# A change to a kernel

A Trainium2 kernel in raw Bass for eight cores. Each change is traced through the code before it is run; then its result is given, and at the end why.

## The inputs

From the reference program:

~~~python
D_MODEL = 2048
BATCH = 1
SEQ = 256
DEPTH = 1
D_MIX = D_MODEL
D_CONV = D_MIX // 2
CONV_GROUPS = 16
CONV_WIDTH = 3
D_MLSTM = D_MIX - D_CONV
MLSTM_HEADS = 4
MLSTM_HEAD_DIM = D_MLSTM // MLSTM_HEADS
MLSTM_CHUNK = 64
N_KEYS = 128
N_EXPERTS = N_KEYS * N_KEYS
PEER_HEADS = 8
PEER_TOPK = 16
D_KEY = 256
PEER_BLOCK = 128
EPS = 1e-6
D_IN_PROJ = 3 * D_CONV + 4 * D_MLSTM + 2 * MLSTM_HEADS
kernel_name = "hymba_conv_mlstm_peer_layer"
_drawn_inputs = setup_inputs
def setup_inputs(seed: int = 0) -> dict:
    key = jax.random.key(seed)
    ks = jax.random.split(key, 16)
    f32 = jnp.float32
    nrm = lambda k, shape, s: jax.random.normal(k, shape, f32) * s
    x = jax.random.normal(ks[0], (BATCH, SEQ, D_MODEL), f32)
    norm_mix_g = 1.0 + nrm(ks[1], (DEPTH, D_MODEL), 0.02)
    w_in = nrm(ks[2], (DEPTH, D_MODEL, D_IN_PROJ), D_MODEL ** -0.5)
    b_igate = nrm(ks[3], (DEPTH, MLSTM_HEADS), 0.1)
    b_fgate = jnp.linspace(3.0, 6.0, MLSTM_HEADS, dtype=f32)[None, :] + nrm(ks[4], (DEPTH, MLSTM_HEADS), 0.1)
    conv_w = nrm(ks[5], (DEPTH, CONV_WIDTH, D_CONV), CONV_WIDTH ** -0.5)
    mlstm_norm_g = 1.0 + nrm(ks[6], (DEPTH, D_MLSTM), 0.02)
    w_out = nrm(ks[7], (DEPTH, D_MIX, D_MODEL), D_MIX ** -0.5)
    norm_ffn_g = 1.0 + nrm(ks[8], (DEPTH, D_MODEL), 0.02)
    w_query = nrm(ks[9], (DEPTH, D_MODEL, PEER_HEADS * D_KEY), D_MODEL ** -0.5)
    sub_keys_1 = nrm(ks[10], (DEPTH, N_KEYS, D_KEY // 2), (D_KEY // 2) ** -0.5)
    sub_keys_2 = nrm(ks[11], (DEPTH, N_KEYS, D_KEY // 2), (D_KEY // 2) ** -0.5)
    expert_u = nrm(ks[12], (DEPTH, N_EXPERTS, D_MODEL), D_MODEL ** -0.5)
    expert_v = nrm(ks[13], (DEPTH, N_EXPERTS, D_MODEL), PEER_HEADS ** -0.5)
    norm_final_g = 1.0 + nrm(ks[14], (D_MODEL,), 0.02)
    return {"x": x, "norm_mix_g": norm_mix_g, "w_in": w_in, "b_igate": b_igate,
            "b_fgate": b_fgate, "conv_w": conv_w, "mlstm_norm_g": mlstm_norm_g,
            "w_out": w_out, "norm_ffn_g": norm_ffn_g, "w_query": w_query,
            "sub_keys_1": sub_keys_1, "sub_keys_2": sub_keys_2, "expert_u": expert_u,
            "expert_v": expert_v, "norm_final_g": norm_final_g}
def setup_inputs(seed=0):
    import zlib
    import numpy as np
    out = dict(_drawn_inputs(seed))
    spreads = {}
    factors = {'b_igate': 200.0, 'mlstm_norm_g': 11.384, 'norm_final_g': 21.516, 'norm_ffn_g': 11.915}
    for name, (base, spread) in spreads.items():
        noise = np.random.default_rng([zlib.crc32(name.encode()), seed]).standard_normal(out[name].shape)
        drawn = base * np.exp(spread * noise) if base else spread * noise
        out[name] = __import__('jax').numpy.asarray(drawn.astype(out[name].dtype))
    for name, factor in factors.items():
        out[name] = (out[name] * factor).astype(out[name].dtype)
    return out
~~~

## The kernel

This version passes the check below. Parts that the changes do not touch are left out, as marked.

~~~python
from contextlib import ExitStack
import concourse.bass as bass
from concourse import mybir
ALU = mybir.AluOpType
ACT = mybir.ActivationFunctionType
AX_X = mybir.AxisListType.X
F32 = mybir.dt.float32
U32 = mybir.dt.uint32
P = 128
CORES = 8
EPS = 1e-6
LOWEST = -3.4028234663852886e38
FAR = 1e30
EXP_FLOOR = -200.0
T, D = 256, 2048
OWN = T // CORES
C = D // P
UC = C // 2
NH, DH = 4, 256
DC, DM = 1024, 1024
NK, DK = 128, 128
PH, TOPK = 8, 16
HALF = TOPK // 2
BLOCK = D // 4
UW = 2048
MATRICES = (("q", 8), ("k", 8), ("cx", 8), ("cc", 8), ("v", 8), ("cb", 8), ("o", 8), ("out", 16),
            ("query0", 8), ("query1", 8))
FIRST = {}
WEIGHT_TILES = 0
for _name, _n in MATRICES:
    FIRST[_name] = WEIGHT_TILES
    WEIGHT_TILES += _n
SLOTS = 16
SMALL = {}
SMALL_W = 0
for _name, _n in (("g_mix", C), ("gate_w", C * 2 * NH), ("b_i", 1), ("b_f", 1), ("start", 1), ("causal", OWN),
                  ("same_token", P), ("taps", 3 * DC // P), ("g_ml", DM // P), ("keys", 2 * NK)):
    SMALL[_name] = slice(SMALL_W, SMALL_W + _n)
    SMALL_W += _n
def hybrid_layer(nc, x, small, gains, weights, expert_u, expert_v, out):
    with ExitStack() as ctx:
        def sb(name, shape, dt=F32):
            return ctx.enter_context(nc.sbuf_tensor(name, shape, dt))
        def sem(name):
            return ctx.enter_context(nc.semaphore(name))
        ring = sb("ring", [P, SLOTS, UW])
        x_nat = sb("x_nat", [P, 2, D])
        xnT = sb("xnT", [P, C, T])
        work = sb("work", [P, 2 * D])
        gate_w = work[:, :].rearrange("p (g k m) -> p g k m", g=2, m=P)
        G = work[:, 0:D]
        GT = work[:, D:2 * D].rearrange("p (k m) -> p k m", m=P)
        sxT = sb("sxT", [P, C, P])
        smalls = sb("smalls", [P, SMALL_W])
        gain_rows = sxT[:, :, :].rearrange("p k m -> p (k m)")[0:4, 0:2 * BLOCK + P]
        g_ffn, g_final = sb("g_ffn", [P, BLOCK]), sb("g_final", [P, BLOCK])
        x_own = sb("x_own", [P, BLOCK])
        ident = sb("ident", [P, P])[:, :]
        place = sb("place", [P, T])
        part = lambda name: smalls[:, SMALL[name]]
        same_token, iota16 = part("same_token"), place[:, 0:TOPK]
        g_mix, start, causal = part("g_mix"), part("start"), part("causal")
        taps = part("taps").rearrange("p (w m) -> p w m", w=3)
        g_ml = part("g_ml").rearrange("p (c h) -> p c h", h=NH)
        keys = part("keys").rearrange("p (s n) -> p s n", s=2)
        rows = sb("rows", [P, 7, T])
        Z, E, LF, F_SUM, A, ONES, VALID = (rows[:, i, :] for i in range(7))
        SEEN_BIAS = rows[:, 3, :]
        q_sb = sb("q_sb", [P, T])
        qT = sb("qT", [P, 2, P])
        sw = sb("sw", [P, T])
        swT = sb("swT", [P, 2, P])
        mixT = sb("mixT", [P, C, OWN])
        x1, xn2, u_nat = G[:, 0:BLOCK], G[:, BLOCK:2 * BLOCK], G[:, 3 * BLOCK:4 * BLOCK]
        xn2T = G[:, 2 * BLOCK:3 * BLOCK].rearrange("p (c m) -> p c m", m=P)
        mixer = work[:, D:2 * D].rearrange("p (i n) -> p i n", n=T)
        by_channel = lambda ap: ap.rearrange("p (m t) -> p m t", m=DC // P)
        uT = by_channel(work[:, D:D + 2 * T])
        conv_y, conv_t = by_channel(mixer[:, 2, :]), by_channel(mixer[:, 3, :])
        cb_sb, h_sb, sig_o = (mixer[:, i, :] for i in range(4, 7))
        stat = sb("stat", [P, 32])
        col = lambda i, n=1: stat[:, i:i + n]
        X_SQ, X_MS, X_ROOT, X_INV, X_TMP = (col(2 * i, 2) for i in range(5))
        M_MAX, F_OWN, M_T, LIMIT, NQ, DEN = (col(10 + i) for i in range(6))
        SQ, MS, ROOT, INV, TMP, WARM, EPS_COL = (col(16 + i) for i in range(7))
        area = x_nat[:, :, :].rearrange("p a d -> p (a d)")
        taken = [0]
        def after_window(words):
            taken[0] += words
            assert taken[0] <= 2 * D
            return area[:, taken[0] - words:taken[0]]
        pairs = lambda n: after_window(2 * n).rearrange("p (s n) -> p s n", s=2)
        scores, left = pairs(NK), pairs(T)
        cand = after_window(T)
        top_v, top_i, top_f = pairs(TOPK), pairs(TOPK).bitcast(U32), pairs(TOPK)
        best_v, best_i = after_window(TOPK), after_window(TOPK).bitcast(U32)
        half_i, half_f, found = pairs(TOPK).bitcast(U32), pairs(TOPK), pairs(TOPK)
        match = after_window(2 * TOPK * TOPK).rearrange("p (s k a) -> p s k a", s=2, a=TOPK)
        idx_f = after_window(TOPK)
        gate, dots, acts = pairs(TOPK), pairs(TOPK), pairs(TOPK)
        total = after_window(2)
        spread = after_window(2 * TOPK * OWN).rearrange("p (g k t) -> p g k t", g=2, t=OWN)
        idx = sb("idx", [P, 2, TOPK], U32)
        ps = ctx.enter_context(nc.psum_tensor("ps", [P, 8, 512], F32))
        flat = ps[:, :, :].rearrange("p b n -> p (b n)")
        chunks = flat.rearrange("p (k t) -> p k t", t=T)
        x_rep = flat[:, 0:D]
        gathered = [sem(f"gathered{s}") for s in range(SLOTS)]
        landed = [sem(f"landed{s}") for s in range(SLOTS)]
        x_landed = [sem(f"x_landed{a}") for a in range(2)]
        small_landed, gains_landed, out_stored = sem("small_landed"), sem("gains_landed"), sem("out_stored")
        constants, own_taken, own_copied = sem("constants"), sem("own_taken"), sem("own_copied")
        gains_spread, gains_copied = sem("gains_spread"), sem("gains_copied")
        tile_used, dotted, summed = sem("tile_used"), sem("dotted"), sem("summed")
        dve_step, warm = sem("dve_step"), sem("warm")
        x_squared, x_mean, x_root, x_inv, xs_dve, xs_act = (
            sem("x_squared"), sem("x_mean"), sem("x_root"), sem("x_inv"), sem("xs_dve"), sem("xs_act"))
        x_turned, xnT_dve, xnT_act = sem("x_turned"), sem("xnT_dve"), sem("xnT_act")
        gate_w_ready, gates_done, gate_act, gate_dve = (
            sem("gate_w_ready"), sem("gates_done"), sem("gate_act"), sem("gate_dve"))
        q_copied, q_turned, qT_ready = sem("q_copied"), sem("q_turned"), sem("qT_ready")
        G_copied, G_turned, GT_ready, S_done, sw_ready, sw_turned, swT_ready = (
            sem("G_copied"), sem("G_turned"), sem("GT_ready"), sem("S_done"), sem("sw_ready"),
            sem("sw_turned"), sem("swT_ready"))
        sx_done, sxT_ready, h_ready, h_squared, h_mean, h_root = (
            sem("sx_done"), sem("sxT_ready"), sem("h_ready"), sem("h_squared"), sem("h_mean"),
            sem("h_root"))
        cx_copied, u_ready, u_turned, uT_ready = (
            sem("cx_copied"), sem("u_ready"), sem("u_turned"), sem("uT_ready"))
        cb_copied, cb_turned, conv_ready = (
            sem("cb_copied"), sem("cb_turned"), sem("conv_ready"))
        o_ready, ml_ready, ml_turned, mix_ready = (
            sem("o_ready"), sem("ml_ready"), sem("ml_turned"), sem("mix_ready"))
        x1_ready, squared, sum_done, root_done, xn2_ready, xn2_turned, xn2T_ready, rep_done = (
            sem("x1_ready"), sem("squared"), sem("sum_done"), sem("root_done"),
            sem("xn2_ready"), sem("xn2_turned"), sem("xn2T_ready"), sem("rep_done"))
        s_done, s_copied, soft_in, soft_out, idx_ready, acts_ready, spread_ready = (
            sem("s_done"), sem("s_copied"), sem("soft_in"), sem("soft_out"), sem("idx_ready"), sem("acts_ready"),
            sem("spread_ready"))
        out_ready = sem("out_ready")
        def slot(n):
            return n % SLOTS
        def wait_landed(eng, n):
            if n < WEIGHT_TILES:
                eng.wait_ge(landed[slot(n)], 16 * (n // SLOTS + 1))
            else:
                eng.wait_ge(gathered[slot(n)], 16 * ((n - WEIGHT_TILES) // SLOTS + 1))
        def u_tile(g, k):
            return WEIGHT_TILES + 2 * TOPK * g + k
        def v_tile(g, k):
            return u_tile(g, k) + TOPK
        def last_of(name):
            return FIRST[name] + dict(MATRICES)[name]
        def free_slot(eng, n):
            before = n - SLOTS
            if before < 0:
                return
            if before < WEIGHT_TILES:
                eng.wait_ge(tile_used, before + 1)
                return
            g, k = divmod(before - WEIGHT_TILES, 2 * TOPK)
            if k < TOPK:
                eng.wait_ge(dotted, g * TOPK + k + 1)
            else:
                eng.wait_ge(summed, g * TOPK + k - TOPK + 1)
        with nc.Block() as block:
            @block.sync
            def _(sp):
                for a in range(2):
                    sp.dma_start(x_nat[:, a, :], x[a * P:(a + 1) * P, :]).then_inc(x_landed[a], 16)
                for n in range(WEIGHT_TILES):
                    free_slot(sp, n)
                    sp.dma_start(ring[:, slot(n), :], weights[n]).then_inc(landed[slot(n)], 16)
                sp.wait_ge(out_ready, 1)
                sp.dma_start(out, x1).then_inc(out_stored, 16)
                sp.wait_ge(out_stored, 16)
            @block.gpsimd
            def _(pool):
                pool.memset(ident, 0.0).then_inc(constants, 1)
                pool.iota(place[:, :], [[1, T]], base=0, channel_multiplier=0,
                          allow_small_or_imprecise_dtypes=True).then_inc(constants, 1)
                pool.wait_ge(constants, 2)
                pool.affine_select(out=ident, in_=ident, compare_op=ALU.not_equal, fill=1.0, base=0,
                                   pattern=[[-1, P]], channel_multiplier=1).then_inc(constants, 1)
                pool.wait_ge(small_landed, 16)
                for g in range(2):
                    src = part("gate_w").rearrange("p (k n) -> p k n", k=C)[:, :, g * NH:(g + 1) * NH]
                    nc.gpsimd.tensor_copy(gate_w[:, g, :, :].rearrange("p k (h t) -> p k h t", h=NH),
                                          src.unsqueeze(3).broadcast_to([P, C, NH, OWN])).then_inc(gate_w_ready, 1)
                for g in range(2):
                    for table, tile in ((expert_u, u_tile), (expert_v, v_tile)):
                        for k in range(TOPK):
                            if tile is u_tile and k % HALF == 0:
                                pool.wait_ge(idx_ready, 2 * g + k // HALF + 1)
                            n = tile(g, k)
                            free_slot(pool, n)
                            pool.indirect_dma_start(
                                ring[:, slot(n), :], None, table,
                                bass.IndirectOffsetOnAxis(ap=idx[:, g, k:k + 1], axis=0))\
                                .then_inc(gathered[slot(n)], 16)
            @block.tensor
            def _(pe):
                def weight_tile(n):
                    wait_landed(pe, n)
                    return ring[:, slot(n), :]
                def project(name, lhs, groups, bank):
                    rows_of, width = P // groups, 1024 // groups
                    for i in range(8):
                        w = weight_tile(FIRST[name] + i)
                        for kk in range(2):
                            k = 2 * i + kk
                            for g in range(groups):
                                last = nc.tensor.matmul(
                                    ps[g * rows_of:(g + 1) * rows_of, bank, 0:width], lhs(k, g),
                                    w[:, kk * 1024 + g * width:kk * 1024 + (g + 1) * width],
                                    start=k == 0, stop=k == C - 1)
                        last.then_inc(tile_used, 1)
                own = lambda k, g: xnT[:, k, T - OWN:T]
                own_and_before = lambda k, g: xnT[:, k, T - 64:T]
                pe.wait_ge(constants, 3)
                pe.wait_ge(x_landed[1], 16)
                for b in range(4):
                    last = nc.tensor.matmul(ps[b * OWN:(b + 1) * OWN, 7, :], ident[:, P - OWN:P],
                                            x_nat[:, 1, b * BLOCK:(b + 1) * BLOCK], start=True, stop=True)
# ... lines 225 to 234 left out
                for g in range(2):
                    for k in range(C):
                        if g == 0 and k % 2 == 0:
                            pe.wait_ge((xnT_dve, xnT_act)[k // 2 % 2], k // 4 * 2 + 2)
                        last = nc.tensor.matmul(ps[:, 0, g * T:(g + 1) * T], gate_w[:, g, k, :], xnT[:, k, :],
                                                start=k == 0, stop=k == C - 1)
                    last.then_inc(gates_done, 1)
# ... lines 242 to 251 left out
                def turn_G(j):
                    pe.wait_ge(G_copied, j + 1)
                    if j >= 2:
                        pe.wait_ge(GT_ready, j - 1)
                    for c in range(4):
                        last = nc.tensor.transpose(ps[:, 2 + j % 2, c * P:(c + 1) * P],
                                                   G[:, j * BLOCK + c * P:j * BLOCK + (c + 1) * P], ident)
                    last.then_inc(G_turned, 1)
# ... lines 260 to 317 left out
                def sum_blocks(r):
                    pe.wait_ge(squared, r + 1)
                    nc.tensor.matmul(ps[:, 5, 0:1], same_token, SQ, start=True, stop=True).then_inc(sum_done, 1)
# ... lines 321 to 330 left out
                for g in range(2):
# ... lines 332 to 338 left out
                    for s in range(2):
                        last = nc.tensor.matmul(ps[:, 7 - g, s * NK:(s + 1) * NK], qT[:, s, :], keys[:, s, :],
                                                start=True, stop=True)
                    last.then_inc(s_done, 1)
                nc.tensor.matmul(ps[:, 4, :], ident, x1, start=True, stop=False, skip_group_check=True)
                for g in range(2):
                    pe.wait_ge(spread_ready, g + 1)
                    for k in range(TOPK):
                        v = weight_tile(v_tile(g, k))
                        for b in range(4):
                            last = nc.tensor.matmul(ps[b * OWN:(b + 1) * OWN, 4, :], spread[:, g, k, :],
                                                    v[:, b * BLOCK:(b + 1) * BLOCK], start=False,
                                                    stop=g == 1 and k == TOPK - 1, skip_group_check=True)
                        last.then_inc(summed, 1)
                sum_blocks(1)
            @block.scalar
            def _(act):
# ... lines 356 to 359 left out
                for a in range(2):
                    act.wait_ge(x_landed[a], 16)
                    nc.scalar.activation(xnT[:, a * UC:(a + 1) * UC, :].rearrange("p k t -> p (k t)"), x_nat[:, a, :], ACT.Square,
                                         accum_out=X_SQ[:, a:a + 1]).then_inc(x_squared, 1)
                act.wait_ge(x_mean, 1)
# ... lines 365 to 369 left out
                for k in range(C):
                    if k // 2 % 2 == 1:
                        act.wait_ge(x_turned, k // 2 + 1)
                        nc.scalar.activation(xnT[:, k, :], chunks[:, k, :], ACT.Copy, scale=g_mix[:, k:k + 1])\
                            .then_inc(xnT_act, 1)
                act.wait_ge(gate_dve, 1)
                nc.scalar.activation(E, E, ACT.Exp, scale=-1.0).then_inc(gate_act, 1)
                act.wait_ge(gate_dve, 2)
                nc.scalar.activation(E, E, ACT.Ln).then_inc(gate_act, 1)
                act.wait_ge(gate_dve, 3)
                nc.scalar.activation(LIMIT, M_T, ACT.Exp, scale=-1.0).then_inc(gate_act, 1)
                nc.scalar.activation(E, A, ACT.Exp).then_inc(gate_act, 1)
                act.wait_ge(gains_spread, 1)
                for i, g in enumerate((g_ffn, g_final)):
# ... lines 384 to 397 left out
                                     ps[:, 2, :].rearrange("p (c b t) -> p c b t", c=4, b=2), ACT.Copy)\
                    .then_inc(uT_ready, 1)
                act.wait_ge(h_ready, 1)
                nc.scalar.activation(q_sb[:, :], h_sb, ACT.Square, accum_out=SQ).then_inc(h_squared, 1)
                act.wait_ge(h_mean, 1)
                nc.scalar.activation(ROOT, MS, ACT.Sqrt).then_inc(h_root, 1)
                act.wait_ge(tile_used, last_of("cb"))
                nc.scalar.activation(cb_sb, ps[:, 1, 0:T], ACT.Copy).then_inc(cb_copied, 1)
                act.wait_ge(tile_used, last_of("o"))
                nc.scalar.activation(sig_o, ps[:, 3, 0:DH], ACT.Sigmoid).then_inc(o_ready, 1)
                act.wait_ge(o_ready, 1)
                nc.scalar.activation(WARM, WARM, ACT.Sqrt)
                def root_of_mean(r):
                    act.wait_ge(sum_done, r + 1)
                    nc.scalar.activation(ROOT, ps[:, 5, 0:1], ACT.Sqrt, scale=1.0 / D, bias=EPS_COL).then_inc(root_done, 1)
                act.wait_ge(x1_ready, 1)
                nc.scalar.activation(xn2, x1, ACT.Square, accum_out=SQ).then_inc(squared, 1)
                root_of_mean(0)
                for g in range(2):
                    act.wait_ge(tile_used, last_of(f"query{g}"))
                    nc.scalar.activation(q_sb[:, :], ps[:, 4 + g, 0:T], ACT.Copy).then_inc(q_copied, 1)
                    act.wait_ge(s_done, g + 1)
                    nc.scalar.activation(scores[:, :, :].rearrange("p s n -> p (s n)"), ps[:, 7 - g, 0:2 * NK], ACT.Copy)\
                        .then_inc(s_copied, 1)
                    if g == 0:
                        act.wait_ge(soft_in, 1)
                        nc.scalar.activation(gate[:, 0, :], gate[:, 0, :], ACT.Exp).then_inc(soft_out, 1)
                for g in range(2):
                    if g:
                        act.wait_ge(soft_in, 2)
                        nc.scalar.activation(gate[:, 1, :], gate[:, 1, :], ACT.Exp).then_inc(soft_out, 1)
                    act.wait_ge(dotted, TOPK * (g + 1))
                    nc.scalar.activation(acts[:, g, :], dots[:, g, :], ACT.Gelu).then_inc(acts_ready, 1)
                nc.scalar.activation(WARM, WARM, ACT.Sqrt)
                act.wait_ge(summed, 2 * TOPK)
                nc.scalar.activation(xn2, ps[:, 4, :], ACT.Square, accum_out=SQ).then_inc(squared, 1)
                root_of_mean(1)
            @block.vector
            def _(dve):
                steps = [0]
                def chain(ins):
                    steps[0] += 1
                    ins.then_inc(dve_step, 1)
                    dve.wait_ge(dve_step, steps[0])
                def inverse_root(ms, root, inv, tmp):
                    chain(nc.vector.reciprocal(inv, root))
                    chain(nc.vector.scalar_tensor_tensor(out=tmp, in0=inv, scalar=-0.5, in1=inv, op0=ALU.mult, op1=ALU.mult))
                    chain(nc.vector.tensor_tensor(tmp, tmp, ms, ALU.mult))
                    chain(nc.vector.scalar_tensor_tensor(out=inv, in0=tmp, scalar=1.5, in1=inv, op0=ALU.add, op1=ALU.mult))
                nc.vector.memset(WARM, 1.0).then_inc(warm, 1)
                nc.vector.memset(EPS_COL, EPS)
                chain(nc.vector.memset(ONES, 1.0))
                dve.wait_ge(own_taken, 1)
                nc.vector.tensor_copy(x_own[:, :], ps[:, 7, :]).then_inc(own_copied, 1)
                dve.wait_ge(x_squared, 2)
                nc.vector.tensor_scalar(X_MS, X_SQ, 1.0 / D, EPS, ALU.mult, ALU.add).then_inc(x_mean, 1)
                dve.wait_ge(x_mean, 1)
                dve.wait_ge(x_root, 1)
                inverse_root(X_MS, X_ROOT, X_INV, X_TMP)
                nc.vector.engine_nop().then_inc(x_inv, 1)
                nc.vector.tensor_scalar(x_nat[:, 0, :], x_nat[:, 0, :], X_INV[:, 0:1], None, ALU.mult).then_inc(xs_dve, 1)
                dve.wait_ge(small_landed, 16)
                for k in range(C):
                    if k // 2 % 2 == 0:
                        dve.wait_ge(x_turned, k // 2 + 1)
                        nc.vector.tensor_scalar(xnT[:, k, :], chunks[:, k, :], g_mix[:, k:k + 1], None, ALU.mult)\
                            .then_inc(xnT_dve, 1)
                dve.wait_ge(constants, 2)
                chain(nc.vector.tensor_scalar(VALID, place[:, :], start, None, ALU.is_ge))
                chain(nc.vector.tensor_copy(SEEN_BIAS, VALID))
                chain(nc.vector.tensor_tensor(SEEN_BIAS[:, T - OWN:T], SEEN_BIAS[:, T - OWN:T], causal, ALU.mult))
                chain(nc.vector.tensor_scalar(SEEN_BIAS, SEEN_BIAS, 1.0, FAR, ALU.subtract, ALU.mult))
                dve.wait_ge(gates_done, 2)
                chain(nc.vector.tensor_scalar(Z, ps[:, 0, T:2 * T], part("b_f"), None, ALU.add))
                nc.vector.scalar_tensor_tensor(out=E, in0=Z, scalar=-1.0, in1=Z, op0=ALU.mult, op1=ALU.max)\
                    .then_inc(gate_dve, 1)
                chain(nc.vector.scalar_tensor_tensor(out=A, in0=ps[:, 0, 0:T], scalar=part("b_i"), in1=SEEN_BIAS,
                                                     op0=ALU.add, op1=ALU.add))
                dve.wait_ge(gate_act, 1)
                nc.vector.tensor_scalar(E, E, 1.0, None, ALU.add).then_inc(gate_dve, 1)
                dve.wait_ge(gate_act, 2)
                chain(nc.vector.scalar_tensor_tensor(out=LF, in0=Z, scalar=0.0, in1=E, op0=ALU.min, op1=ALU.subtract))
                chain(nc.vector.tensor_tensor(LF, LF, VALID, ALU.mult))
                chain(nc.vector.tensor_tensor_scan(F_SUM, ONES, LF, 0.0, ALU.mult, ALU.add))
                chain(nc.vector.tensor_tensor(A, A, F_SUM, ALU.subtract))
                chain(nc.vector.tensor_reduce(M_MAX, A, AX_X, ALU.max))
                chain(nc.vector.tensor_scalar(M_MAX, M_MAX, 0.0, None, ALU.max))
                chain(nc.vector.tensor_tensor(Z[:, 0:OWN], F_SUM[:, T - OWN:T], same_token[:, 0:OWN], ALU.mult))
                chain(nc.vector.tensor_reduce(F_OWN, Z[:, 0:OWN], AX_X, ALU.add))
                chain(nc.vector.tensor_tensor(M_T, F_OWN, M_MAX, ALU.add))
                nc.vector.tensor_scalar(A, A, M_MAX, EXP_FLOOR, ALU.subtract, ALU.max).then_inc(gate_dve, 1)
                dve.wait_ge(q_turned, 1)
# ... lines 490 to 497 left out
                dve.wait_ge(sw_ready, 1)
                chain(nc.vector.tensor_reduce(NQ, sw[:, :], AX_X, ALU.add))
                chain(nc.vector.scalar_tensor_tensor(out=DEN, in0=NQ, scalar=-1.0, in1=NQ, op0=ALU.mult, op1=ALU.max))
                chain(nc.vector.tensor_tensor(DEN, DEN, LIMIT, ALU.max))
# ... lines 502 to 510 left out
                def tap(w, dst):
                    return nc.vector.tensor_tensor(dst, uT[:, :, 30 + w:30 + w + OWN],
                                                   taps[:, w, :].unsqueeze(2).broadcast_to([P, 8, OWN]), ALU.mult)
# ... lines 514 to 518 left out
                dve.wait_ge(tile_used, last_of("v"))
                nc.vector.tensor_scalar(h_sb, ps[:, 0, 0:DH], DEN, None, ALU.mult).then_inc(h_ready, 1)
                dve.wait_ge(h_squared, 1)
                nc.vector.tensor_scalar(MS, SQ, 1.0 / DH, EPS, ALU.mult, ALU.add).then_inc(h_mean, 1)
                dve.wait_ge(h_mean, 1)
                dve.wait_ge(h_root, 1)
# ... lines 525 to 537 left out
                def inverse_root_of_mean(r):
                    dve.wait_ge(root_done, r + 1)
                    chain(nc.vector.tensor_scalar(MS, ps[:, 5, 0:1], 1.0 / D, EPS, ALU.mult, ALU.add))
                    chain(nc.vector.reciprocal(INV, ROOT))
                    chain(nc.vector.scalar_tensor_tensor(out=TMP, in0=INV, scalar=MS, in1=INV, op0=ALU.mult, op1=ALU.mult))
                    chain(nc.vector.tensor_scalar(TMP, TMP, -0.5, 1.5, ALU.mult, ALU.add))
                dve.wait_ge(tile_used, last_of("out"))
                nc.vector.tensor_tensor(x1, ps[:, 4, :], x_own[:, :], ALU.add).then_inc(x1_ready, 1)
                dve.wait_ge(squared, 1)
                dve.wait_ge(gains_copied, 2)
# ... lines 548 to 552 left out
                def top8(groups):
                    for src, values, places, _ in groups:
                        last = nc.vector.max(values[:, 0:HALF], src)
                    chain(last)
                    for src, values, places, _ in groups:
                        last = nc.vector.max_index(places[:, 0:HALF], values[:, 0:HALF], src)
                    return last
                def next8(groups):
                    for src, values, _, spare in groups:
                        last = nc.vector.match_replace(spare, values[:, 0:HALF], src, LOWEST)
                    chain(last)
                    for _, values, _, spare in groups:
                        last = nc.vector.max(values[:, HALF:], spare)
                    chain(last)
                    for _, values, places, spare in groups:
                        last = nc.vector.max_index(places[:, HALF:], values[:, HALF:], spare)
                    return last
                def experts_of(g, i):
                    ks = slice(i * HALF, (i + 1) * HALF)
                    spots = [P, 2, HALF, TOPK]
                    nc.vector.tensor_scalar(half_i[:, 0, ks], best_i[:, ks], 4, None, ALU.logical_shift_right)
                    chain(nc.vector.tensor_scalar(half_i[:, 1, ks], best_i[:, ks], 15, None, ALU.bitwise_and))
                    chain(nc.vector.tensor_copy(half_f[:, :, ks], half_i[:, :, ks]))
                    chain(nc.vector.tensor_tensor(match[:, :, ks, :], half_f[:, :, ks].unsqueeze(3).broadcast_to(spots),
                                                  iota16.unsqueeze(1).unsqueeze(1).broadcast_to(spots), ALU.is_equal))
                    chain(nc.vector.tensor_tensor(match[:, :, ks, :], match[:, :, ks, :],
                                                  top_f.unsqueeze(2).broadcast_to(spots), ALU.mult))
                    chain(nc.vector.tensor_reduce(found[:, :, ks], match[:, :, ks, :], AX_X, ALU.add))
                    chain(nc.vector.scalar_tensor_tensor(out=idx_f[:, ks], in0=found[:, 0, ks], scalar=float(NK),
                                                         in1=found[:, 1, ks], op0=ALU.mult, op1=ALU.add))
                    nc.vector.tensor_copy(idx[:, g, ks], idx_f[:, ks]).then_inc(idx_ready, 1)
                def query_turned(g):
                    dve.wait_ge(q_turned, g + 2)
                    nc.vector.tensor_copy(qT[:, :, :].rearrange("p c m -> p (c m)"), ps[:, 4 + g, T:2 * T])\
                        .then_inc(qT_ready, 1)
                def choose(g):
                    dve.wait_ge(s_copied, g + 1)
                    by_key = [(scores[:, s, :], top_v[:, s, :], top_i[:, s, :], left[:, s, 0:NK]) for s in range(2)]
                    chain(top8(by_key))
                    chain(next8(by_key))
                    chain(nc.vector.tensor_tensor(cand.rearrange("p (a b) -> p a b", b=TOPK),
                                                  top_v[:, 0, :].unsqueeze(2).broadcast_to([P, TOPK, TOPK]),
                                                  top_v[:, 1, :].unsqueeze(1).broadcast_to([P, TOPK, TOPK]), ALU.add))
                    nc.vector.tensor_copy(top_f, top_i)
                    by_pair = [(cand, best_v, best_i, left[:, 0, :])]
                    chain(top8(by_pair))
                    experts_of(g, 0)
                    chain(next8(by_pair))
                    experts_of(g, 1)
                    nc.vector.tensor_scalar(gate[:, g, :], best_v[:, :], best_v[:, 0:1], None, ALU.subtract)\
                        .then_inc(soft_in, 1)
                    dve.wait_ge(soft_out, g + 1)
                    chain(nc.vector.tensor_reduce(total[:, g:g + 1], gate[:, g, :], AX_X, ALU.add))
                    chain(nc.vector.reciprocal(total[:, g:g + 1], total[:, g:g + 1]))
                    chain(nc.vector.tensor_scalar(gate[:, g, :], gate[:, g, :], total[:, g:g + 1], None, ALU.mult))
                def dot(g, k):
                    n = u_tile(g, k)
                    wait_landed(dve, n)
                    u = ring[:, slot(n), :]
                    nc.vector.scalar_tensor_tensor(out=u, in0=u, scalar=1.0, in1=x_rep, op0=ALU.mult, op1=ALU.mult,
                                                   accum_out=dots[:, g, k:k + 1]).then_inc(dotted, 1)
                def weigh(g):
                    dve.wait_ge(acts_ready, g + 1)
                    chain(nc.vector.tensor_tensor(acts[:, g, :], acts[:, g, :], gate[:, g, :], ALU.mult))
                    nc.vector.tensor_tensor(spread[:, g, :, :], acts[:, g, :].unsqueeze(2).broadcast_to([P, TOPK, OWN]),
                                            same_token[:, 0:OWN].unsqueeze(1).broadcast_to([P, TOPK, OWN]), ALU.mult)\
                        .then_inc(spread_ready, 1)
                query_turned(0)
                choose(0)
                query_turned(1)
                dve.wait_ge(rep_done, 1)
                for k in range(TOPK):
                    dot(0, k)
                weigh(0)
                choose(1)
                for k in range(TOPK):
                    dot(1, k)
                weigh(1)
                dve.wait_ge(squared, 2)
                chain(nc.vector.tensor_tensor(x1, ps[:, 4, :], g_final[:, :], ALU.mult))
                inverse_root_of_mean(1)
                nc.vector.tensor_scalar(x1, x1, INV, TMP, ALU.mult, ALU.mult).then_inc(out_ready, 1)
def build_program():
    nc = bass.Bass("TRN2", target_bir_lowering=False)
    dram = lambda name, shape, kind="ExternalInput": nc.dram_tensor(name, shape, F32, kind=kind).ap()
    hybrid_layer(nc, dram("x_window", (T, D)), dram("small", (P, SMALL_W)), dram("gains", (4, 2 * BLOCK + P)),
                 dram("weights", (WEIGHT_TILES, P, UW)), dram("expert_u", (NK * NK, D)), dram("expert_v", (NK * NK, D)),
                 dram("out", (P, BLOCK), "ExternalOutput"))
    return nc
def kernel(x, norm_mix_g, w_in, b_igate, b_fgate, conv_w, mlstm_norm_g, w_out, norm_ffn_g, w_query, sub_keys_1,
           sub_keys_2, expert_u, expert_v, norm_final_g):
    import numpy as np
    from concourse.bass_utils import run_bass_kernel_spmd
    arr = lambda a: np.asarray(a)
    x, w_in, w_out, w_query = arr(x)[0], arr(w_in)[0], arr(w_out)[0], arr(w_query)[0]
    def two_chunks(w):
        return w.reshape(8, 2, P, 1024).transpose(0, 2, 1, 3).reshape(8, P, UW)
    cols = lambda c0: w_in[:, c0:c0 + 1024]
    k_T = cols(3 * DC + DM).T.reshape(NH, 2, P, 4, BLOCK).transpose(3, 1, 2, 0, 4).reshape(8, P, UW)
    tiles = {"q": two_chunks(cols(3 * DC)), "k": k_T, "cx": two_chunks(cols(0)), "cc": two_chunks(cols(2 * DC)),
             "v": two_chunks(cols(3 * DC + 2 * DM)), "cb": two_chunks(cols(DC)), "o": two_chunks(cols(3 * DC + 3 * DM)),
             "out": w_out.reshape(C, P, UW), "query0": two_chunks(w_query[:, 0:1024]),
# ... lines 655 to 659 left out
    shared = {
        "g_mix": chunk_cols(arr(norm_mix_g)[0]),
        "gate_w": w_in[:, -2 * NH:].reshape(C, P, 2 * NH).transpose(1, 0, 2).reshape(P, -1),
        "b_i": by_head(arr(b_igate)[0]), "b_f": by_head(arr(b_fgate)[0]),
        "same_token": (token[:, None] == token[None, :]).astype(np.float32),
        "taps": arr(conv_w)[0].reshape(3, DC // P, P).transpose(2, 0, 1).reshape(P, -1),
        "g_ml": arr(mlstm_norm_g)[0].reshape(NH, 2, P).transpose(2, 1, 0).reshape(P, -1),
        "keys": np.concatenate([arr(sub_keys_1)[0].T, arr(sub_keys_2)[0].T], axis=1),
        "causal": (np.arange(OWN)[None, :] <= token[:, None]).astype(np.float32),
    }
    rows_of_block = (np.arange(P)[None, :] // OWN == np.arange(4)[:, None]).astype(np.float32)
    gains = np.concatenate([arr(norm_ffn_g)[0].reshape(4, BLOCK), arr(norm_final_g).reshape(4, BLOCK), rows_of_block], axis=1)
    eu, ev = arr(expert_u)[0], arr(expert_v)[0]
    in_maps = []
    for c in range(CORES):
        end = (c + 1) * OWN
        window = np.concatenate([np.zeros((T - end, D), np.float32), x[:end]])
        consts = dict(shared, start=np.full((P, 1), T - end, np.float32))
        in_maps.append({"x_window": window, "small": np.concatenate([consts[name] for name in SMALL], axis=1),
                        "gains": gains, "weights": weights, "expert_u": eu, "expert_v": ev})
    r = run_bass_kernel_spmd(build_program(), in_maps, core_ids=list(range(CORES)))
    return np.concatenate([r.results[c]["out"].reshape(4, OWN, BLOCK).transpose(1, 0, 2).reshape(OWN, D)
                           for c in range(CORES)])[None]
~~~

## The check

Each version is built for the chip and then run in the instruction-level simulator with its race detector on. The run must end, and the outputs must be finite and agree with the reference within bounds. A version can fail by a data race, a semaphore race, a deadlock, NaN or inf, wrong values, a read of memory that it has not written, or a refusal by the build. The simulator fills memory that was never written with NaN and refuses most reads of bytes that still belong to an earlier tile.

## Change 1, to the kernel above

~~~diff
--- before.py
+++ after.py
@@ -100,7 +100,9 @@
         gate, dots, acts = pairs(TOPK), pairs(TOPK), pairs(TOPK)
         total = after_window(2)
         spread = after_window(2 * TOPK * OWN).rearrange("p (g k t) -> p g k t", g=2, t=OWN)
-        idx = sb("idx", [P, 2, TOPK], U32)
+        idx, v_idx = sb("idx", [P, 2, TOPK], U32), sb("v_idx", [P, 2, TOPK], U32)
+        unused = after_window(TOPK)
+        products = [xnT[:, i * UC:(i + 1) * UC, :].rearrange("p k t -> p (k t)") for i in range(2)]
         ps = ctx.enter_context(nc.psum_tensor("ps", [P, 8, 512], F32))
         flat = ps[:, :, :].rearrange("p b n -> p (b n)")
         chunks = flat.rearrange("p (k t) -> p k t", t=T)
@@ -134,9 +136,9 @@
         x1_ready, squared, sum_done, root_done, xn2_ready, xn2_turned, xn2T_ready, rep_done = (
             sem("x1_ready"), sem("squared"), sem("sum_done"), sem("root_done"),
             sem("xn2_ready"), sem("xn2_turned"), sem("xn2T_ready"), sem("rep_done"))
-        s_done, s_copied, soft_in, soft_out, idx_ready, acts_ready, spread_ready = (
+        s_done, s_copied, soft_in, soft_out, idx_ready, acts_ready, v_idx_ready, spread_ready = (
             sem("s_done"), sem("s_copied"), sem("soft_in"), sem("soft_out"), sem("idx_ready"), sem("acts_ready"),
-            sem("spread_ready"))
+            sem("v_idx_ready"), sem("spread_ready"))
         out_ready = sem("out_ready")
         def slot(n):
             return n % SLOTS
@@ -146,9 +148,9 @@
             else:
                 eng.wait_ge(gathered[slot(n)], 16 * ((n - WEIGHT_TILES) // SLOTS + 1))
         def u_tile(g, k):
-            return WEIGHT_TILES + 2 * TOPK * g + k
+            return WEIGHT_TILES + TOPK * g + k
         def v_tile(g, k):
-            return u_tile(g, k) + TOPK
+            return u_tile(g, k) + 2 * TOPK
         def last_of(name):
             return FIRST[name] + dict(MATRICES)[name]
         def free_slot(eng, n):
@@ -158,11 +160,11 @@
             if before < WEIGHT_TILES:
                 eng.wait_ge(tile_used, before + 1)
                 return
-            g, k = divmod(before - WEIGHT_TILES, 2 * TOPK)
-            if k < TOPK:
-                eng.wait_ge(dotted, g * TOPK + k + 1)
+            m = before - WEIGHT_TILES
+            if m < 2 * TOPK:
+                eng.wait_ge(dotted, m + 1)
             else:
-                eng.wait_ge(summed, g * TOPK + k - TOPK + 1)
+                eng.wait_ge(summed, m - 2 * TOPK + 1)
         with nc.Block() as block:
             @block.sync
             def _(sp):
@@ -188,16 +190,24 @@
                     nc.gpsimd.tensor_copy(gate_w[:, g, :, :].rearrange("p k (h t) -> p k h t", h=NH),
                                           src.unsqueeze(3).broadcast_to([P, C, NH, OWN])).then_inc(gate_w_ready, 1)
                 for g in range(2):
-                    for table, tile in ((expert_u, u_tile), (expert_v, v_tile)):
-                        for k in range(TOPK):
-                            if tile is u_tile and k % HALF == 0:
-                                pool.wait_ge(idx_ready, 2 * g + k // HALF + 1)
-                            n = tile(g, k)
-                            free_slot(pool, n)
-                            pool.indirect_dma_start(
-                                ring[:, slot(n), :], None, table,
-                                bass.IndirectOffsetOnAxis(ap=idx[:, g, k:k + 1], axis=0))\
-                                .then_inc(gathered[slot(n)], 16)
+                    for k in range(TOPK):
+                        if k % HALF == 0:
+                            pool.wait_ge(idx_ready, 2 * g + k // HALF + 1)
+                        n = u_tile(g, k)
+                        free_slot(pool, n)
+                        pool.indirect_dma_start(
+                            ring[:, slot(n), :], None, expert_u,
+                            bass.IndirectOffsetOnAxis(ap=idx[:, g, k:k + 1], axis=0))\
+                            .then_inc(gathered[slot(n)], 16)
+                for g in range(2):
+                    pool.wait_ge(v_idx_ready, g + 1)
+                    for k in range(TOPK):
+                        n = v_tile(g, k)
+                        free_slot(pool, n)
+                        pool.indirect_dma_start(
+                            ring[:, slot(n), :], None, expert_v,
+                            bass.IndirectOffsetOnAxis(ap=v_idx[:, g, k:k + 1], axis=0),
+                            bounds_check=NK * NK - 1, oob_is_err=False).then_inc(gathered[slot(n)], 16)
             @block.tensor
             def _(pe):
                 def weight_tile(n):
@@ -419,13 +429,9 @@
                     act.wait_ge(s_done, g + 1)
                     nc.scalar.activation(scores[:, :, :].rearrange("p s n -> p (s n)"), ps[:, 7 - g, 0:2 * NK], ACT.Copy)\
                         .then_inc(s_copied, 1)
-                    if g == 0:
-                        act.wait_ge(soft_in, 1)
-                        nc.scalar.activation(gate[:, 0, :], gate[:, 0, :], ACT.Exp).then_inc(soft_out, 1)
-                for g in range(2):
-                    if g:
-                        act.wait_ge(soft_in, 2)
-                        nc.scalar.activation(gate[:, 1, :], gate[:, 1, :], ACT.Exp).then_inc(soft_out, 1)
+                    act.wait_ge(soft_in, g + 1)
+                    nc.scalar.activation(gate[:, g, :], gate[:, g, :], ACT.Exp).then_inc(soft_out, 1)
+                for g in range(2):
                     act.wait_ge(dotted, TOPK * (g + 1))
                     nc.scalar.activation(acts[:, g, :], dots[:, g, :], ACT.Gelu).then_inc(acts_ready, 1)
                 nc.scalar.activation(WARM, WARM, ACT.Sqrt)
@@ -607,27 +613,30 @@
                     chain(nc.vector.tensor_scalar(gate[:, g, :], gate[:, g, :], total[:, g:g + 1], None, ALU.mult))
                 def dot(g, k):
                     n = u_tile(g, k)
+                    done = TOPK * g + k
+                    if done >= 2:
+                        dve.wait_ge(dotted, done - 1)
                     wait_landed(dve, n)
                     u = ring[:, slot(n), :]
-                    nc.vector.scalar_tensor_tensor(out=u, in0=u, scalar=1.0, in1=x_rep, op0=ALU.mult, op1=ALU.mult,
+                    nc.vector.scalar_tensor_tensor(out=products[k % 2], in0=u, scalar=1.0, in1=x_rep, op0=ALU.mult, op1=ALU.mult,
                                                    accum_out=dots[:, g, k:k + 1]).then_inc(dotted, 1)
                 def weigh(g):
                     dve.wait_ge(acts_ready, g + 1)
                     chain(nc.vector.tensor_tensor(acts[:, g, :], acts[:, g, :], gate[:, g, :], ALU.mult))
+                    chain(nc.vector.tensor_scalar(unused, acts[:, g, :], 0.0, float(NK * NK), ALU.is_equal, ALU.mult))
+                    nc.vector.tensor_tensor(v_idx[:, g, :], unused, idx[:, g, :], ALU.add).then_inc(v_idx_ready, 1)
                     nc.vector.tensor_tensor(spread[:, g, :, :], acts[:, g, :].unsqueeze(2).broadcast_to([P, TOPK, OWN]),
                                             same_token[:, 0:OWN].unsqueeze(1).broadcast_to([P, TOPK, OWN]), ALU.mult)\
                         .then_inc(spread_ready, 1)
                 query_turned(0)
                 choose(0)
                 query_turned(1)
+                choose(1)
                 dve.wait_ge(rep_done, 1)
-                for k in range(TOPK):
-                    dot(0, k)
-                weigh(0)
-                choose(1)
-                for k in range(TOPK):
-                    dot(1, k)
-                weigh(1)
+                for g in range(2):
+                    for k in range(TOPK):
+                        dot(g, k)
+                    weigh(g)
                 dve.wait_ge(squared, 2)
                 chain(nc.vector.tensor_tensor(x1, ps[:, 4, :], g_final[:, :], ALU.mult))
                 inverse_root_of_mean(1)
~~~

### Trace

1. The diff in order.
 - Buffers: adds `v_idx` [P,2,16] U32, `unused` (16 words of the `x_nat` area) and `products`, two 2048-word views of `xnT`.
 - Semaphores: adds `v_idx_ready`.
 - Tile numbers: all 32 u tiles now come before all 32 v tiles; `free_slot` is rewritten.
 - Pool: u gathers first, then v gathers through `v_idx` with `bounds_check=NK*NK - 1, oob_is_err=False`.
 - ScalarE: Exp for both groups moves into the score loop.
 - VectorE: `dot` writes `products[k % 2]` and waits on `dotted`; `weigh` makes `v_idx`; `choose(1)` moves before the dots.

2. Space. The window words are scores 256, left 512, cand 256, top_* 96, best_* 32, half/found 96, match 512, idx_f 16, gate/dots/acts 96, total 2 and spread 1024, which is 2898. `unused` makes 2914, under 4096, so the assert holds.
 SBUF bytes: ring 131072; x_nat, xnT and work 49152; sxT 8192; smalls 595*4 = 2380; g_ffn and g_final 4096; x_own 2048; ident 512; place 1024; rows 7168; q_sb, qT, sw and swT 4096; mixT 2048; stat 128; idx 128. The sum is 212044, and `v_idx` makes 212172. The Trainium skill's SBUF page gives about 208 KiB usable, 212992 bytes. That leaves several hundred bytes, which small alignment losses do not use up.

3. Numbering. `WEIGHT_TILES` is 88. The u tiles are 88..103 and 104..119; v tiles are 120..135 and 136..151. `wait_landed` for n=88, 104, 120, 136 (all slot 8) asks 16, 32, 48, 64. Each slot receives exactly four gathers in that order, so the counts agree.

4. Slot reuse. n=88 has before=72: `tile_used >= 73`. n=103: `tile_used >= 88`. n=104 has m=0: `dotted >= 1`. n=119: `dotted >= 16`. n=120 has m=16: `dotted >= 17`, the dot of tile 104. n=135: `dotted >= 32`. n=136 has m=32: `summed >= 1`, the sum of tile 120. n=151: `summed >= 16`. Each gather waits for the consumer of its slot's previous tile. That consumer waited for the full 16 of the earlier DMA, so no two gathers in flight share a semaphore. The data and semaphore orders close together.

5. Can the new Pool order deadlock? The Pool first needs `idx_ready` 1..4. `choose(0)` and `choose(1)` supply these before any dot and need no gather. The u gathers of group 1 need `dotted` 1..16, from group 0. Then `v_idx_ready >= 1` comes from `weigh(0)`, which needs `acts_ready >= 1`, which needs `dotted >= 16`. v(0,k) needs `dotted >= 17+k`, served by u(1,k), which was issued before it. v(1,0) needs `v_idx_ready >= 2` after all dots and `summed >= 1`, which PE gives after `spread_ready >= 1`. There is no cycle.

6. Can `choose(1)` before `rep_done` hang? Its scores need `s_done >= 2`, thus `qT_ready` 3 from `query_turned(1)`, which still precedes it. ScalarE's g=0 trip waits `soft_in >= 1`, gives `soft_out` 1 and moves to query1; g=1 waits `soft_in >= 2`, given inside `choose(1)` before VectorE waits `soft_out >= 2`. The line producing `rep_done` is left out; the printed PE line for `s_done` needs only `qT` and `keys`, and nothing printed makes PE wait for a dot before `spread_ready`. The circle stays open.

7. Does `choose(1)` overwrite state still in use? ScalarE refills `scores` only after `s_done >= 2`, which follows `query_turned(1)`, issued after the final `chain` of `choose(0)`. That chain waits on a later instruction than every read of scores, cand, best and found; VectorE is strict FIFO by the skill. `idx[:,1]` is disjoint from `idx[:,0]`, which the Pool may still be reading. `gate[:,0]` is kept separate from `gate[:,1]`.

8. `products` over `xnT`: who else may touch those bytes? The printed writers are the ScalarE Square and the scaling lines, consumed by PE after `xnT_dve`/`xnT_act`. VectorE has waited `tile_used >= last_of("out")`, and `rep_done` and `q_turned >= 3` from PE. Matmuls complete in program order by the skill's TensorE page, so projections before "out" are finished reading. Some PE lines are left out, but the printed PE work after `s_done` 2 reads ident, x1, spread, v and same_token only, and `s_done` 2 precedes the dots through `s_copied`. Shape is 8*256 = 2048, equal to `x_rep`.

9. Double buffering in `dot`. done=2 waits `dotted >= 1`: dot 0 has finished with `products[0]`. done=16 (g=1, k=0) waits `dotted >= 15`, covering dot 14, the last user of `products[0]`. done=31 waits 30, covering dot 29. Parity carries across groups because TOPK is even. The u row is now read only, and operands are SBUF and one PSUM input, which is legal.

10. `weigh`. acts times gate is chained, then `unused = (acts == 0) * 16384` is chained, then `v_idx = unused + idx`. `idx` was filled by `experts_of`, followed by chained instructions. The sum is at most 32767, exact in the fp32 datapath; VectorE converts integer operands, so float plus U32 into U32 is workable. `v_idx_ready` is attached to that write, so the Pool reads finished bytes. Could `weigh(1)` overwrite `unused` under the first add? The dots between wait on `dotted` increments of later FIFO instructions, so the add has completed.

11. Skipped rows. An index of 16384 or more exceeds the bound 16383 and its row is not moved, so the slot keeps older bytes on that partition. Are they written and finite? Slot 8 held a full u tile 104 before v tile 120, since u gathers carry legal indices. Before 136 it holds v rows or that u row. All are finite, and the dot no longer replaces them with products. The matching `spread` column is acts 0 times `same_token`, so each such row contributes zero. Negative zero also compares equal and is equally harmless. The Trainium skill does not say how a skipped row counts toward completion; the SWDGE rule that all 16 engines post their increment whatever the shape points to the full 16.

12. PSUM. Dots read banks 0..3 while PE accumulates in bank 4; the x1 seed precedes group 0's sums as before. ScalarE reads banks 4..7 for queries before `soft_in` 2, and nothing moved meets PE there.

13. Weighing: no fault was found. The riskiest new access is PE's read of a v slot whose rows were partly skipped; it is closed by the full u gather into the same slot plus the exact zero in `spread`. The residual risk is the bounds-checked gather's handling and the mixed-type add. The forecast is a pass.

Verdict before the run: it passes the check (chance of passing: 85 in 100).

### Result

The version passed the check. It also gave the right result on a Trainium2 chip.

## Why change 1 passed

A near version failed with a data race:

~~~text
RaceCondition: Single-core race (core 0)
WRITE(xnT) without proper synchronization with prior op WRITE(xnT) which is DVE instruction #151, but this WRITE is only synchronized with DVE instructions through #150.
Prior Instruction I-1844 : DVE TensorScalarPtr out=[dt.float32@xnT_set:[[4096, 128], [1, 2048]], dt.float32@x_nat_set+1808:[[4096, 128], [1, 1]]] in=[dt.float32@ring_set+16384:[[32768, 128], [1, 2048]], 1, dt.float32@ps_set:[[4096, 128], [1, 2048]]] op0=AluOpType.mult reverse0=False op1=AluOpType.mult reverse1=False apply_transpose=False is_tensor_scalar_addr=False is_scalar_tensor_tensor=True is_tensor_tensor_scan=False negate_second_output=False  update:S[dotted]++1
[cut]
~~~

From that version to this one:

~~~diff
--- before.py
+++ after.py
@@ -103,5 +103,5 @@
         idx, v_idx = sb("idx", [P, 2, TOPK], U32), sb("v_idx", [P, 2, TOPK], U32)
         unused = after_window(TOPK)
-        products = xnT[:, 0:UC, :].rearrange("p k t -> p (k t)")
+        products = [xnT[:, i * UC:(i + 1) * UC, :].rearrange("p k t -> p (k t)") for i in range(2)]
         ps = ctx.enter_context(nc.psum_tensor("ps", [P, 8, 512], F32))
         flat = ps[:, :, :].rearrange("p b n -> p (b n)")
@@ -614,7 +614,10 @@
                 def dot(g, k):
                     n = u_tile(g, k)
+                    done = TOPK * g + k
+                    if done >= 2:
+                        dve.wait_ge(dotted, done - 1)
                     wait_landed(dve, n)
                     u = ring[:, slot(n), :]
-                    nc.vector.scalar_tensor_tensor(out=products, in0=u, scalar=1.0, in1=x_rep, op0=ALU.mult, op1=ALU.mult,
+                    nc.vector.scalar_tensor_tensor(out=products[k % 2], in0=u, scalar=1.0, in1=x_rep, op0=ALU.mult, op1=ALU.mult,
                                                    accum_out=dots[:, g, k:k + 1]).then_inc(dotted, 1)
                 def weigh(g):
~~~

The place most easily broken is the scratch output of `dot`. Before this change each dot wrote back into its own ring row; now all 32 share two halves of `xnT`, so one dot overwrites an earlier dot's product.

In the near version, `products = xnT[:, 0:UC, :]` is one buffer, and the only wait between consecutive dots of a group is `wait_landed`, which waits for the gather and not for the earlier dot. The message shows a `WRITE(xnT)` against a prior `WRITE(xnT)`, DVE instruction #151, ordered only through #150. The printed prior instruction is a dot reading the ring at 16384 (slot 8) and incrementing `dotted`. Its accumulator at word 1808 of `x_nat` is `dots[:, 0, 0]`, so it is dot 0. The later write is cut from the message, but in the printed code only other dots write `xnT` after dot 0.

The Trainium skill's VectorE page states that queue order does not make a same-engine read after a write safe without a wait. The message asks the same of a second write to the same bytes.

The passing version alternates `products[k % 2]` and adds `dve.wait_ge(dotted, done - 1)`. Dot 2 waits for 1, so dot 0 is complete; dot 16 waits for 15, covering dot 14; dot 31 waits for 30, covering dot 29. Neighbouring dots use different halves and may still overlap.

The skipped v rows hold finite gathered u or v rows, and their `spread` factors are zero.

The trace in hindsight. The forecast was right. Step 9 decided it. Steps 7 and 10 hold, though not by queue order alone: each has a wait for the increment of a later VectorE instruction, and such a wait covers the earlier ones, as the message counts order "through #150". In step 7 it is the chained wait ending `choose(0)`, with `s_copied` and `qT_ready` guarding the score path. In step 10, `dotted >= 30` before the last dot counts group 1 dots issued after the add, and the chained multiply of `weigh(1)` waits once more before `unused` is rewritten. Step 1 is false in saying that Exp for both groups moves: group 0's was already in the score loop, and only group 1's moves. Step 8's list of later PE reads leaves out `SQ`, read by `sum_blocks(1)`; it is not in `xnT`, so the conclusion stands. The result settles the mixed-type add, and the bounds-checked gather for these inputs; how many rows were skipped is not printed. Steps 6 and 8 rested partly on left-out lines.

To carry over. When a VectorE loop's output moves from per-trip buffers to shared scratch, check that between the last instruction that wrote the same half and each rewrite there is a wait for the increment of that instruction or of a later VectorE compute instruction, or an explicit drain, including across the group boundary.
